# A change to a kernel

A Trainium2 kernel in Tile for eight cores. Each change is traced through the code before it is run; then its result is given, and at the end why.

## The inputs

From the reference program:

~~~python
D_MODEL = 1024
BATCH = 1
SEQ = 1024
DEPTH = 1
CHUNK = 128
GM_GROUPS = 8
GM_WIDTH = 512
GM_GROUP_DIM = GM_WIDTH // GM_GROUPS
N_HEADS = 8
N_KV_HEADS = 2
HEAD_DIM = 64
Q_PER_KV = N_HEADS // N_KV_HEADS
Q_WIDTH = N_HEADS * HEAD_DIM
KV_WIDTH = N_KV_HEADS * HEAD_DIM
WINDOW = 128
BLOCK = 128
N_BRANCH = 2
D_FF = ((-(-8 * D_MODEL // 3) + 255) // 256) * 256
IN_WIDTH = 2 * GM_WIDTH + Q_WIDTH + 2 * KV_WIDTH + N_BRANCH * D_MODEL
N_MOD = 6
EPS = 1e-6
NEG_INF = -1e30
kernel_name = "hybrid_gmlp_swa_alibi_adaln_encoder"
_drawn_inputs = setup_float32
def setup_float32(seed: int = 0) -> dict:
    key = jax.random.key(0)
    ks = jax.random.split(key, 20)
    f32 = jnp.float32
    def nrm(k, shape, scale):
        return jax.random.normal(k, shape, f32) * scale
    def gain(k, shape):
        return 1.0 + 0.02 * jax.random.normal(k, shape, f32)
    L, D = DEPTH, D_MODEL
    return {
        "x": nrm(ks[0], (BATCH, SEQ, D), 1.0),
        "c": nrm(ks[1], (BATCH, D), 1.0),
        "w_ada": nrm(ks[2], (L, D, N_MOD * D), 0.5 * D ** -0.5),
        "b_ada": nrm(ks[3], (L, N_MOD * D), 0.02),
        "norm1_g": gain(ks[4], (L, D)),
        "w_in": nrm(ks[5], (L, D, IN_WIDTH), D ** -0.5),
        "gm_v_g": gain(ks[6], (L, GM_WIDTH)),
        "gm_w_s": nrm(ks[7], (L, GM_GROUPS, CHUNK, CHUNK), CHUNK ** -0.5),
        "gm_b_s": gain(ks[8], (L, GM_GROUPS, CHUNK)),
        "q_norm_g": gain(ks[9], (L, HEAD_DIM)),
        "k_norm_g": gain(ks[10], (L, HEAD_DIM)),
        "attn_sink": nrm(ks[11], (L, N_HEADS), 0.5),
        "w_a": nrm(ks[12], (L, GM_WIDTH, D), GM_WIDTH ** -0.5),
        "w_b": nrm(ks[13], (L, Q_WIDTH, D), Q_WIDTH ** -0.5),
        "w_o": nrm(ks[14], (L, D, D), D ** -0.5),
        "norm2_g": gain(ks[15], (L, D)),
        "w_ffn_in": nrm(ks[16], (L, D, 2 * D_FF), D ** -0.5),
        "w_ffn_out": nrm(ks[17], (L, D_FF, D), D_FF ** -0.5),
    }
def setup_float32(seed=0):
    import zlib
    import numpy as np
    out = dict(_drawn_inputs(seed))
    spreads = {}
    factors = {'b_ada': 2.792,
     'norm1_g': 8.0,
     'gm_v_g': 8.0,
     'gm_b_s': 8.0,
     'q_norm_g': 8.0,
     'k_norm_g': 8.0,
     'attn_sink': 8.0,
     'norm2_g': 8.0}
    for name, (base, spread) in spreads.items():
        noise = np.random.default_rng([zlib.crc32(name.encode()), seed]).standard_normal(out[name].shape)
        drawn = base * np.exp(spread * noise) if base else spread * noise
        out[name] = __import__('jax').numpy.asarray(drawn.astype(out[name].dtype))
    for name, factor in factors.items():
        out[name] = (out[name] * factor).astype(out[name].dtype)
    return out
def setup_inputs():
    return {k: jnp.asarray(v).astype(jnp.bfloat16) for k, v in setup_float32(0).items()}
~~~

## The kernel

This version passes the check below.

~~~python
import numpy as np
import ml_dtypes
import concourse.bass as bass
import concourse.tile as tile
from concourse import mybir
from concourse.masks import make_identity
from concourse.replica_groups import logical_to_physical_core_id as l2p
from concourse.libnrt import get_dma_mask_from_physical, CoreAddress
F32 = mybir.dt.float32
BF = mybir.dt.bfloat16
ALU = mybir.AluOpType
AF = mybir.ActivationFunctionType
ET = mybir.EngineType
MUL, ADD, MIN, POW = ALU.mult, ALU.add, ALU.min, ALU.pow
EPS = 1e-6
NFT = 11
PIECES = ((0, 0, 2), (0, 2, 2), (1, 0, 1), (1, 1, 1), (1, 2, 1), (1, 3, 1))
def input_shard_spec():
    return {
        "x": (None, ("core_a", "core_b"), None),
        "c": (None, ("core_a", "core_b", "hbm")),
        "w_ada": (None, ("core_a", "core_b", "hbm"), None),
        "gm_v_g": (None, "hbm"),
        "gm_w_s": (None, "hbm", None, None),
        "gm_b_s": (None, "hbm", None),
        "attn_sink": (None, "hbm"),
        "w_a": (None, None, "hbm"),
        "w_b": (None, None, "hbm"),
        "w_o": (None, "hbm", None),
        "w_ffn_out": (None, "hbm", None),
    }
def route(arm, dst_rank):
    base = arm.logical - arm.logical % 8
    to = l2p(base + dst_rank, arm.node_id_4)
    a = CoreAddress.from_physical(to)
    return dict(pid=a.pnc, routing_id=a.rid, dma_engine_mask=get_dma_mask_from_physical(arm.pa.phys, to))
def bias_table():
    tab = np.zeros((8, 128, 768), np.float32)
    for b in range(8):
        p0 = b - b % 2
        sc = 1.0 if b % 2 == 0 else 1.0 / 16
        q = np.arange(128)[:, None]
        s = np.arange(128)[None, :]
        for i in range(2):
            for kk in range(3):
                kb, qb = p0 - 1 + i + kk, p0 + i
                dist = np.abs(kb * 128 + s - qb * 128 - q)
                ok = (dist <= 128) & (0 <= kb < 8)
                tab[b, :, i * 384 + kk * 128:i * 384 + kk * 128 + 128] = np.where(ok, dist * sc, 1e30)
    return tab.reshape(1024, 768).astype(ml_dtypes.bfloat16)
def kernel(tc, ins, outs):
    nc = tc.nc
    V, S, G, PE, SP = nc.vector, nc.scalar, nc.gpsimd, nc.tensor, nc.sync
    out = outs[0]
    tab = nc.inline_tensor(bias_table(), name="bias_base")
    g2d = nc.dram_tensor("g2d", [1024], F32)
    loads = []
    def after(d, other):
        tc.add_manual_dep(d.ins, other.ins.name, mybir.DependencyInfo(mybir.DependencyClass.Sync, mybir.DependencyReason.DATA), reason="queue depth")
    def load(dst, src, depth=3, dep=None):
        d = SP.dma_start(out=dst, in_=src)
        if dep is not None:
            after(d, dep)
        elif depth and len(loads) >= depth:
            after(d, loads[-depth])
        loads.append(d)
        return d
    def small(dst, src):
        SP.dma_start(out=dst, in_=src)
    with tc.sbuf_pool(name="sb", bufs=1) as sb, tc.sbuf_pool(name="wk", bufs=2) as wk, \
            tc.psum_pool(name="ps", bufs=8) as pp, \
            tc.manual_schedule(engines={ET.PE, ET.DVE, ET.Activation, ET.Pool, ET.SP}):
        def T(name, shape, dt=BF, on=None):
            return sb.tile(shape, dt, name=name, tag=on or name)
        def bank(shape, dt=F32):
            return pp.tile(shape, dt, name="bank", tag="bank")
        cs = T("cs", [128, 1]); ada1 = T("ada1", [128, 2048]); ada2 = T("ada2", [128, 4096])
        xs = T("xs", [128, 2, 1024])
        wqkv = T("wqkv", [128, 8, 384]); wv = T("wv", [128, 8, 256]); wu = T("wu", [128, 8, 256])
        wga = T("wga", [128, 8, 512]); wgb = T("wgb", [128, 8, 512])
        ws = T("ws", [128, 4, 128]); wsT = T("wsT", [128, 4, 128])
        base = T("base", [128, 768]); bias = T("bias", [128, 4, 768])
        wa = T("wa", [128, 4, 512]); wb = T("wb", [128, 4, 512]); wo = T("wo", [128, 4, 1024])
        wfi = [T(f"wfi{c}", [128, 2, 8, 512]) for c in range(2)]
        wfos = []
        pack = T("pack", [64, 128]); packq = T("packq", [2, 128]); sink = T("sink", [128, 4]); vgain = T("vgain", [128, 256])
        bsb = T("bsb", [128, 2, 128])
        all1 = T("all1", [128, 8, 16], F32); all2 = T("all2", [128, 8, 32], F32)
        kv = T("kv", [128, 4, 192])
        svx = T("svx", [128, 2], F32); svr = T("svr", [128, 2], F32)
        ina = T("ina", [128, 2, 2, 128]); inb = T("inb", [128, 2, 2, 128])
        inar = T("inar", [128, 2, 2, 128]); inbr = T("inbr", [128, 2, 2, 128])
        prx = T("prx", [128, 2, 8, 128])
        erx = T("erx", [128, 2, 512])
        gat = [T(f"gat{q}", [128, 4, n, 2, 128]) for q, (blk, g0, n) in enumerate(PIECES)]
        xT = T("xT", [128, 2, 8, 128]); hT = T("hT", [128, 8, 256])
        w_ada = ins["w_ada"][0]
        small(ada1[:, 0:1024], w_ada[:, 0:1024])
        small(cs[:], ins["c"][0, :].unsqueeze(1))
        small(ada1[:, 1024:2048], w_ada[:, 1024:2048])
        nhalf = T("nhalf", [128, 12], F32)
        V.memset(nhalf[:], -0.5)
        tiny = T("tiny", [128, 1], F32)
        S.activation(tiny[:], nhalf[:, 0:1], AF.Gelu_apprx_tanh)
        row = lambda nm: ins[nm][0, :].rearrange("(k p) -> k p", p=128)
        G.dma_start(out=pack[0:48, :], in_=row("b_ada"))
        for i in range(2):
            SP.dma_start(out=xs[:, i, :], in_=ins["x"][0, i * 128:i * 128 + 128, :])
        pid = SP.partition_id()
        h = pid % 2
        w_in = ins["w_in"][0].rearrange("(k p) n -> p k n", p=128)
        load(wqkv[:, 0:2, 0:256], w_in[:, 0:2, bass.ds(1024 + h * 256, 256)], depth=0)
        def load_kv(k0, dep=None):
            for j in (0, 1):
                load(wqkv[:, k0:k0 + 4, 256 + j * 64:320 + j * 64], w_in[:, k0:k0 + 4, bass.ds(1536 + j * 128 + h * 64, 64)], depth=0, dep=dep)
        warm = T("warm", [128, 512])
        V.memset(warm[:], 0.0)
        ones = T("ones", [128, 1])
        V.memset(ones[:], 1.0)
        oneb = T("oneb", [128, 128])
        V.memset(oneb[:], 1.0)
        idf = T("idf", [128, 128], F32); idb = T("idb", [128, 128])
        make_identity(nc, idf[:])
        G.dma_start(out=pack[56:64, :], in_=row("norm2_g"))
        after(S.dma_start(out=pack[48:56, :], in_=row("norm1_g")), V.tensor_copy(idb[:], idf[:]))
        wt = bank([128, 512])
        def heat(n, dst=None):
            for _ in range(n):
                PE.matmul(dst or wt[:], warm[:, 0:128], warm[:, 0:384] if dst else warm[:], start=True, stop=True)
        hq = PE.partition_id() % 2
        hd = V.partition_id() % 2
        heat(4)
        with tc.collective(replica_groups=[list(range(8))], sems=24,
                           shared_outs=[t[:] for t in (all1, all2, svr, inar, inbr, prx, erx, *gat)] + [kv[:, 0, :], kv[:, 3, :]]) as cc:
            sem = list(cc.sems)
            hp = G.partition_id() % 2
            nsem = [0]
            def newsem():
                nsem[0] += 1
                return sem[nsem[0] - 1]
            def p2p(*pairs, wait=True):
                ss = [newsem()] * len(pairs)
                for arm in tc.SwitchCoreId([ET.Pool], n=128):
                    for (dst, src), s in zip(pairs, ss):
                        cc.remote_dma(dst, src, remote_sem=s, **route(arm, arm.logical % 8 ^ 1))
                def got():
                    cc.wait_inc(ss[0], 16 * len(pairs), acquire=[dst for dst, _ in pairs])
                return got() if wait else got
            def hops(arm, src_rank):
                return bin(get_dma_mask_from_physical(l2p(arm.logical - arm.logical % 8 + src_rank, arm.node_id_4), arm.pa.phys)).count("1")
            th = T("th", [128, 1], F32); thc = T("thc", [128, 1], F32); cb = T("cb", [128, 1])
            S.activation(th[:], cs[:], AF.Tanh, scale=0.5)
            V.tensor_scalar(thc[:], th[:], 0.5, 0.5, MUL, ADD)
            V.tensor_tensor(cb[:], thc[:], cs[:], MUL)
            xh = T("xh", [128, 2, 1024])
            ss = T("ssx", [128, 2, 2], F32); sm = T("smx", [128, 2], F32); rs = T("rsx", [128, 2], F32)
            def sumsq(i):
                S.activation(xh[:, i, 0:512], xs[:, i, 0:512], AF.Square, scale=1.0 / 32, accum_out=ss[:, i, 0:1])
                V.tensor_tensor_reduce(xh[:, i, 512:1024], xs[:, i, 512:1024], xs[:, i, 512:1024], 1.0 / 1024, EPS, MUL, ADD, accum_out=ss[:, i, 1:2])
            def rstd(i):
                V.tensor_tensor(sm[:, i:i + 1], ss[:, i, 0:1], ss[:, i, 1:2], ADD)
                G.tensor_tensor(rs[:, i:i + 1], sm[:, i:i + 1], nhalf[:, 0:1], POW)
            xr = [bank([128, 8, 128], BF) for _ in range(2)]
            xp = bank([128, 8, 128], BF)
            xq = [bank([128, 3, 128]) for _ in range(3)]
            dgx = T("dgx", [128, 128])
            def xtrans(dst, src, i):
                for k in range(8):
                    PE.transpose(dst[:, k, :], src[:, i, k * 128:k * 128 + 128], idb[:])
            def gemv(w, n, m=None):
                m = m or bank([128, n])
                for j in range(n):
                    PE.matmul(m[:, j:j + 1], w[:, j * 128:j * 128 + 128], cb[:], start=True, stop=True)
                return m
            def spread(m, every, n, name):
                part = T("gm" + name, [128, n], F32)
                d = V.tensor_copy(part[:], m[:])
                sm_ = newsem()
                inc = cc.remote_dma_broadcast_einops(every[:], part[:], remote_sem=sm_, repeat="R p f -> S p R f")
                return d, lambda: cc.wait_inc(sm_, inc, acquire=[every[:]])
            def gather_mod(every, n, bias_, name):
                t = T("md" + name, [128, n], F32)
                V.tensor_reduce(t[:], every[:].rearrange("p r f -> p f r"), mybir.AxisListType.X, ADD)
                V.tensor_tensor(t[:], t[:], bias_, ADD)
                return t
            m1 = gemv(ada1, 16, wt[:, 0:16])
            sent1, got1 = spread(m1, all1, 16, "1")
            sumsq(0)
            heat(2, xq[0][:])
            xtrans(xr[0], xs, 0)
            pk = wt[:, 64:128]
            PE.matmul(pk, pack[:], idb[0:64, 0:64], start=True, stop=True)
            rstd(0)
            sumsq(1)
            xtrans(xr[1], xs, 1)
            heat(2, xq[0][:])
            vec = T("vec", [128, 64], F32)
            rstd(1)
            V.tensor_scalar(xh[:, 0, 0:512], xs[:, 0, 0:512], rs[:, 0:1], None, MUL)
            V.tensor_copy(vec[:], pk)
            heat(2)
            S.activation(xh[:, 0, 512:1024], xs[:, 0, 512:1024], AF.Copy, scale=rs[:, 0:1])
            xtrans(xp, xh, 0)
            got1()
            for i, nm in enumerate(("q_norm_g", "k_norm_g")):
                G.dma_start(out=packq[i:i + 1, :].rearrange("p (d n) -> p d n", d=2), in_=ins[nm][0:1, :].unsqueeze(1).to_broadcast([1, 2, 64]))
            G.dma_start(out=sink[:], in_=ins["attn_sink"][0, :].partition_broadcast(128))
            load(wqkv[:, 2:4, 0:256], w_in[:, 2:4, bass.ds(1024 + h * 256, 256)], dep=sent1)
            load_kv(0)
            load(wqkv[:, 4:8, 0:256], w_in[:, 4:8, bass.ds(1024 + h * 256, 256)], depth=0)
            load_kv(4)
            load(wv[:, 0:4, :], w_in[:, 0:4, bass.ds(512 + h * 256, 256)], depth=0)
            load(base[:], tab[bass.ds(pid * 128, 128), :], depth=0)
            load(wv[:, 4:8, :], w_in[:, 4:8, bass.ds(512 + h * 256, 256)], depth=5)
            load(wu[:, 0:4, :], w_in[:, 0:4, bass.ds(h * 256, 256)], depth=5)
            load(wu[:, 4:8, :], w_in[:, 4:8, bass.ds(h * 256, 256)], depth=5)
            smalls = []
            smalls.append((vgain[:], ins["gm_v_g"][0, :].partition_broadcast(128)))
            for par in (0, 1):
                smalls.append((bsb[par * 64:par * 64 + 64, :, :], ins["gm_b_s"][0].rearrange("(gp par) t -> par gp t", par=2)[par].partition_broadcast(64)))
            for w, col in ((wga, 1792), (wgb, 2816)):
                for k0 in (0, 2, 4, 6):
                    load(w[:, k0:k0 + 2, :], w_in[:, k0:k0 + 2, bass.ds(col + h * 512, 512)], depth=4 if w is wga else 3)
                    if smalls and w is wgb:
                        small(*smalls.pop(0))
                if w is wga:
                    load(ws[:], ins["gm_w_s"][0].rearrange("g t s -> t g s"))
            for k in range(0, 4096, 1024):
                load(ada2[:, k:k + 1024], w_ada[:, 2048 + k:3072 + k])
            for w, nm in ((wa, "w_a"), (wb, "w_b")):
                r = ins[nm][0]
                load(w[:, 0:2, :], r[bass.ds(h * 256, 256), :].rearrange("(k p) n -> p k n", p=128))
                load(w[:, 2:4, :], r[bass.ds(256 - h * 256, 256), :].rearrange("(k p) n -> p k n", p=128))
            for k in range(4):
                load(wo[:, k, :], ins["w_o"][0, k * 128:k * 128 + 128, :])
            w_fi = ins["w_ffn_in"][0].rearrange("(k p) n -> p k n", p=128)
            fi = lambda gu, c: w_fi[:, :, bass.ds(h * 1408 + gu * 2816 + c * 512, 512 if c < 2 else 384)]
            def load_fi(c):
                for k0 in (0, 2, 4, 6):
                    for gu in (0, 1):
                        load(wfi[c][:, gu, k0:k0 + 2, :], fi(gu, c)[:, k0:k0 + 2, :])
            def load_fi2():
                for gu, on in enumerate(("ada2", "wqkv")):
                    w = T(f"wfi2{gu}", [128, 8, 384], on=on)
                    wfi2.append(w)
                    for k0, k1 in ((0, 3), (3, 6), (6, 8)):
                        load(w[:, k0:k1, :], fi(gu, 2)[:, k0:k1, :])
            wfi2 = []
            def load_fo():
                places = ((0, 2, "xs"), (2, 2, "xh"), (4, 2, "ada1"), (6, 2, "wv"), (8, 2, "wu"), (10, 1, "hT"))
                for half in range(2):
                    if half:
                        for side, off in ((0, h), (1, 1 - h)):
                            small(gt2[:, side, :, :].unsqueeze(1), g2d[:].rearrange("(g hh c) -> hh g c", hh=2, c=128)[bass.ds(off, 1)].partition_broadcast(128))
                    for i, (f0, nf, on) in enumerate(places):
                        if half == 0:
                            w = T(f"wfo{f0}", [128, 2, nf, 512], on=on)
                            wfos.extend((w, f) for f in range(nf))
                        w = wfos[f0][0]
                        src = ins["w_ffn_out"][0, f0 * 128:(f0 + nf) * 128, half * 512:half * 512 + 512]
                        load(w[:, half, :, :], src.rearrange("(f p) n -> p f n", p=128))
            load_fi(0)
            load_fi(1)
            md1 = gather_mod(all1, 16, vec[:, 0:16], "1")
            V.tensor_scalar(dgx[:], idb[:], rs[:, 1:2], None, MUL)
            sh1 = md1[:, 0:8]
            a1 = T("a1", [128, 8], F32)
            V.scalar_tensor_tensor(a1[:], md1[:, 8:16], 1.0, vec[:, 48:56], ADD, MUL)
            for k in range(8):
                PE.matmul(xq[k // 3][:, k % 3, :], xs[:, 1, k * 128:k * 128 + 128], dgx[:], start=True, stop=True)
            for i, k in [(0, k) for k in range(8)] + [(1, 6), (1, 7)]:
                src = xp[:, k, :] if i == 0 else xq[2][:, k - 6, :]
                V.tensor_scalar(hT[:, k, i * 128:i * 128 + 128], src, a1[:, k:k + 1], sh1[:, k:k + 1], MUL, ADD)
            for k in range(6):
                S.activation(hT[:, k, 128:256], xq[k // 3][:, k % 3, :], AF.Identity, bias=sh1[:, k:k + 1], scale=a1[:, k:k + 1])
            S.activation(xT[:, 0, :, :], xr[0][:], AF.Copy)
            A = [bank([128, 384]) for _ in range(2)]
            VP = bank([128, 2, 256])
            def z_mm(out_, k, i, w):
                PE.matmul(out_, hT[:, k, i * 128:i * 128 + 128], w, start=k == 0, stop=k == 7)
            for k, i in [(0, 0), (1, 0)] + [(k + 2 * (1 - i), i) for k in range(6) for i in (1, 0)] + [(6, 1), (7, 1)]:
                z_mm(A[i][:], k, i, wqkv[:, k, :])
            uT = T("uT", [128, 2, 256])
            up = bank([128, 2, 256])
            qk = T("qk", [128, 2, 6, 64])
            ssk = T("ssk", [128, 2], F32); rk = T("rk", [128, 2], F32)
            ssq = T("ssq", [128, 2, 4], F32); rq = T("rq", [128, 2, 4], F32)
            gv = T("gv", [128, 2, 256]); vh = T("vh", [128, 2, 256])
            sqk = wk.tile([128, 2, 64], F32, name="sqk", bufs=1)
            sqq = [wk.tile([128, 4, 64], F32, name="sqq") for _ in range(2)]
            for i in range(2):
                S.activation(sqk[:, i, :], A[i][:, 256:320], AF.Square, scale=0.125, accum_out=ssk[:, i:i + 1])
            for i in range(2):
                S.activation(sqq[i][:], A[i][:, 0:256], AF.Square, scale=0.125)
            for i in range(2):
                S.activation(kv[:, 1 + i, 128:192], A[i][:, 320:384], AF.Copy)
            for j in range(4):
                V.tensor_scalar(bias[:, j, :], base[:], 2.0 ** -(j + 1), None, MUL)
            l2 = T("l2", [128, 4, 385], F32)
            gqk = T("gqk", [128, 1], F32)
            pkq = bank([128, 2], BF)
            PE.transpose(pkq[:], packq[:], idb[0:2, 0:2])
            vecq = T("vecq", [128, 2], F32)
            V.tensor_copy(vecq[:], pkq[:])
            V.scalar_tensor_tensor(gqk[:], vecq[:, 0:1], -0.125, vecq[:, 1:2], MUL, MUL)
            V.tensor_scalar(ssk[:], ssk[:], EPS, None, ADD)
            G.tensor_tensor(rk[:], ssk[:], nhalf[:, 0:2], POW)
            nsink = T("nsink", [128, 4], F32)
            V.tensor_scalar(nsink[:], sink[:], -1.0, None, MUL)
            for i in range(2):
                V.tensor_reduce(ssq[:, i, :], sqq[i][:], mybir.AxisListType.X, ADD)
            V.tensor_scalar(qk[:, 0, 4:6, :], A[0][:, 256:320].unsqueeze(1).to_broadcast([128, 2, 64]), rk[:, 0:1], None, MUL)
            V.tensor_scalar(ssq[:], ssq[:], EPS, None, ADD)
            V.tensor_scalar(qk[:, 1, 4:6, :], A[1][:, 256:320].unsqueeze(1).to_broadcast([128, 2, 64]), rk[:, 1:2], None, MUL)
            for i in range(2):
                G.tensor_tensor(rq[:, i, :], ssq[:, i, :], nhalf[:, 0:4], POW)
            for j in range(4):
                V.tensor_copy(l2[:, j, 384:385], nsink[:, j:j + 1])
            S.activation(xT[:, 1, :, :], xr[1][:], AF.Copy)
            tk = bank([128, 2, 128], BF)
            for i in range(2):
                for k in range(8):
                    if (i, k) == (1, 7):
                        for i2 in range(2):
                            PE.transpose(tk[:, i2, :], qk[:, i2, 4:6, :].rearrange("p a b -> p (a b)"), idb[:])
                    z_mm(VP[:, i, :], k, i, wv[:, k, :])
            def u_mm(t, k):
                PE.matmul(up[:, t, :], wu[:, k, t * 128:t * 128 + 128], hT[:, k, :], start=k == 0, stop=k == 7)
            V.tensor_copy(kv[:, 1:3, 0:128], tk[:])
            sh = newsem()
            for arm in tc.SwitchCoreId([ET.Pool], n=128):
                r = arm.logical % 8
                cc.remote_dma(kv[:, 3, :], kv[:, 1, :], remote_sem=sh, **route(arm, (r + 6) % 8))
                cc.remote_dma(kv[:, 0, :], kv[:, 2, :], remote_sem=sh, **route(arm, (r + 2) % 8))
                cc.wait_inc(sh, hops(arm, (r + 6) % 8) + hops(arm, (r + 2) % 8), acquire=[kv[:, 0, :], kv[:, 3, :]])
            S.activation(gv[:], VP[:], AF.Gelu_apprx_tanh)
            def vss(i):
                V.tensor_tensor_reduce(vh[:, i, :], gv[:, i, :], gv[:, i, :], 1.0, 0.0, MUL, ADD, accum_out=svx[:, i:i + 1])
            qT = T("qT", [128, 2, 2, 128])
            tq = bank([128, 2, 2, 128], BF)
            def qmul(i):
                V.tensor_tensor(qk[:, i, 0:4, :], A[i][:, 0:256].rearrange("p (a b) -> p a b", b=64), rq[:, i, :].unsqueeze(2).to_broadcast([128, 4, 64]), MUL)
            def qtrans(i):
                for hh in range(2):
                    PE.transpose(tq[:, i, hh, :], qk[:, i, 2 * hh:2 * hh + 2, :].rearrange("p a b -> p (a b)"), idb[:])
            def qevac(i):
                V.tensor_scalar(qT[:, i, :, :], tq[:, i, :, :], gqk[:, 0:1], None, MUL)
            qmul(0)
            for t in range(2):
                for k in range(8):
                    if (t, k) == (1, 4):
                        qtrans(0)
                    u_mm(t, k)
            vss(0)
            qevac(0)
            vss(1)
            got_sv = p2p((svr[:], svx[:]), wait=False)
            qmul(1)
            S.activation(uT[:], up[:], AF.Gelu_apprx_tanh)
            S.activation(tiny[:], nhalf[:, 0:1], AF.Exp)
            got_sv()
            tg = [T("tga", [128, 2, 4, 128]), T("tgb", [128, 2, 4, 128])]
            def gate_mm(s, blk, gp=None, ts=range(4)):
                w = (wga, wgb)[s]
                gp = gp or bank([128, 4, 128])
                for t in ts:
                    for k in range(8):
                        PE.matmul(gp[:, t, :], w[:, k, t * 128:t * 128 + 128], hT[:, k, blk * 128:blk * 128 + 128], start=k == 0, stop=k == 7)
                return gp
            def gate(s, blk, gp=None, t0=0):
                S.activation(tg[s][:, blk, t0:4, :], (gp or gate_mm(s, blk))[:, t0:4, :], AF.Tanh, scale=0.5)
            svt = T("svt", [128, 2], F32); rv = T("rv", [128, 2], F32)
            pr = T("pr", [128, 2, 4, 385])
            mn = T("mn", [128, 2, 4], F32); den = T("den", [128, 2, 4], F32); rd = T("rd", [128, 2, 4], F32)
            pT = T("pT", [128, 2, 3, 4, 128])
            Ls = {}
            def logit(i, j):
                L = bank([128, 384])
                p0 = (j % 2) * 64
                PE.matmul(L[:], qT[p0:p0 + 64, i, j // 2, :], kv[p0:p0 + 64, i:i + 3, 0:128], start=True, stop=True)
                Ls[i, j] = L
            def smax(i, j):
                V.tensor_tensor_reduce(l2[:, j, 0:384], Ls[i, j][:], bias[:, j, i * 384:i * 384 + 384], 1.0, nsink[:, j:j + 1], ADD, MIN, accum_out=mn[:, i, j:j + 1])
                S.activation(pr[:, i, j, :], l2[:, j, :], AF.Exp, bias=mn[:, i, j:j + 1], scale=-1.0, accum_out=den[:, i, j:j + 1])
            def sdiv(i, j):
                V.reciprocal(rd[:, i, j:j + 1], den[:, i, j:j + 1])
                V.tensor_scalar(pr[:, i, j, 0:384], pr[:, i, j, 0:384], rd[:, i, j:j + 1], None, MUL)
            def ptrans(i):
                tps = []
                for hh in range(2):
                    tp = bank([128, 2, 3, 128], BF)
                    for jj in range(2):
                        for kb in range(3):
                            PE.transpose(tp[:, jj, kb, :], pr[:, i, 2 * hh + jj, kb * 128:kb * 128 + 128], idb[:])
                    tps.append(tp)
                return tps
            def pevac(i, hh, tps, eng):
                dst = pT[:, i, :, 2 * hh:2 * hh + 2, :].rearrange("p k j q -> p j k q")
                if eng is V:
                    V.tensor_copy(dst, tps[hh][:])
                else:
                    S.activation(dst, tps[hh][:], AF.Copy)
            def av_mm(i):
                O = bank([128, 2, 128])
                for par in range(2):
                    for kb in range(3):
                        PE.matmul(O[par * 64:par * 64 + 64, :, :], kv[:, i + kb, 128:192], pT[:, i, kb, par::2, :], start=kb == 0, stop=kb == 2)
                return O
            def av_send(i, O):
                V.tensor_copy(inb[:, i, :, :], O[:])
                return p2p((inbr[:, i, :, :], inb[:, i, :, :]), wait=False)
            ma = T("ma", [128, 2, 4, 128])
            mT = T("mT", [128, 2, 4, 128])
            def merge_mm(s, blk, t0, n):
                w, own, rcv = ((wa, ina, inar), (wb, inb, inbr))[s]
                ab = bank([128, n, 128])
                for t in range(n):
                    for k in range(4):
                        rhs = own[:, blk, k, :] if k < 2 else rcv[:, blk, k - 2, :]
                        PE.matmul(ab[:, t, :], w[:, k, (t0 + t) * 128:(t0 + t + 1) * 128], rhs, start=k == 0, stop=k == 3)
                return ab
            def merge_v(s, blk, t0, n, ab):
                dst = (ma, mT)[s][:, blk, t0:t0 + n, :]
                V.scalar_tensor_tensor(dst, tg[s][:, blk, t0:t0 + n, :], 1.0, ab[:], ADD, MUL)
                if s == 1:
                    V.tensor_tensor(dst, dst, ma[:, blk, t0:t0 + n, :], ADD)
            def merge(s, blk):
                n = 4 if s == 0 else 2
                for t0 in range(0, 4, n):
                    merge_v(s, blk, t0, n, merge_mm(s, blk, t0, n))
            gp00 = gate_mm(0, 0, ts=(0,))
            for j in range(4):
                logit(0, j)
            qtrans(1)
            smax(0, 0)
            qevac(1)
            gate(0, 0, gate_mm(0, 0, gp00, (1, 2, 3)))
            wsp = bank([128, 4, 128], BF)
            for g in range(4):
                PE.transpose(wsp[:, g, :], ws[:, g, :], idb[:])
            S.activation(wsT[:], wsp[:], AF.Copy)
            logit(1, 0)
            logit(1, 1)
            gp01 = gate_mm(0, 1)
            smax(0, 1)
            V.tensor_tensor(svt[:], svr[:], svx[:], ADD)
            V.tensor_scalar(svt[:], svt[:], 1.0 / 512, EPS, MUL, ADD)
            G.tensor_tensor(rv[:], svt[:], nhalf[:, 0:2], POW)
            smax(0, 2)
            for i in range(2):
                V.scalar_tensor_tensor(vh[:, i, :], gv[:, i, :], rv[:, i:i + 1], vgain[:], MUL, MUL)
            M = bank([128, 2, 2, 128])
            for i in range(2):
                for g in range(4):
                    PE.matmul(M[(g % 2) * 64:(g % 2) * 64 + 64, i, g // 2, :], vh[:, i, g * 64:g * 64 + 64], wsT[:, g, :], start=True, stop=True)
            logit(1, 2)
            logit(1, 3)
            sdiv(0, 0)
            smax(0, 3)
            mix = wk.tile([128, 2, 2, 128], F32, name="mix", bufs=1)
            V.tensor_tensor(mix[:, 1, :, :], M[:, 1, :, :], bsb[:], ADD)
            S.activation(mix[:, 0, :, :], M[:, 0, :, :], AF.Copy)
            G.tensor_tensor(mix[:, 0, :, :], mix[:, 0, :, :], bsb[:], ADD)
            G.tensor_tensor(ina[:, 0, :, :], mix[:, 0, :, :], uT[:, :, 0:128], MUL)
            sdiv(0, 1)
            V.tensor_tensor(ina[:, 1, :, :], mix[:, 1, :, :], uT[:, :, 128:256], MUL)
            got_ina = p2p((inar[:], ina[:]), wait=False)
            gate(0, 1, gp01)
            gp10 = gate_mm(1, 0)
            smax(1, 0)
            sdiv(0, 2)
            sdiv(0, 3)
            smax(1, 1)
            gate(1, 0, gp10)
            tps = ptrans(0)
            m2 = gemv(ada2, 32)
            sdiv(1, 0)
            pevac(0, 0, tps, V)
            pevac(0, 1, tps, S)
            smax(1, 2)
            _, got2 = spread(m2, all2, 32, "2")
            got_ina()
            sdiv(1, 1)
            gp11 = gate_mm(1, 1, ts=(0, 1))
            smax(1, 3)
            O = av_mm(0)
            got_b0 = av_send(0, O)
            S.activation(tg[1][:, 1, 0:2, :], gp11[:, 0:2, :], AF.Tanh, scale=0.5)
            sdiv(1, 2)
            got2()
            sdiv(1, 3)
            merge(0, 0)
            tps = ptrans(1)
            pevac(1, 0, tps, V)
            pevac(1, 1, tps, S)
            merge(0, 1)
            got_b0()
            merge_v(1, 0, 0, 2, merge_mm(1, 0, 0, 2))
            O = av_mm(1)
            got_b1 = av_send(1, O)
            merge_v(1, 0, 2, 2, merge_mm(1, 0, 2, 2))
            got_b1()
            md2 = gather_mod(all2, 32, vec[:, 16:48], "2")
            gt1h = T("gt1h", [128, 8], F32); a2 = T("a2", [128, 8], F32)
            sh2 = md2[:, 8:16]
            V.tensor_scalar(gt1h[:], md2[:, 0:8], 0.5, None, MUL)
            V.scalar_tensor_tensor(a2[:], md2[:, 16:24], 1.0, vec[:, 56:64], ADD, MUL)
            gt2 = T("gt2", [128, 2, 4, 128], F32, on="l2")
            load_fi2()
            SP.dma_start(out=g2d[:].rearrange("(d p) -> p d", p=128), in_=md2[:, 24:32])
            load_fo()
            ptx = T("ptx", [128, 2, 8, 128])
            x1 = T("x1", [128, 2, 8, 128], on="wga")
            xa = T("xa", [128, 2, 8, 129], on="pr")
            hx = T("hx", [128, 2, 8, 129], on="pT")
            x1b = T("x1b", [128, 2, 4, 128])
            V.tensor_copy(xa[:, 0, :, 128], sh2)
            V.tensor_copy(hx[:, 0, :, 128], sh2)
            def wout(blk):
                po = [bank([128, 4, 128]) for _ in range(2)]
                for k0 in (0, 2):
                    for half in range(2):
                        for d in range(4):
                            for k in (k0, k0 + 1):
                                PE.matmul(po[half][:, d, :], wo[:, k, (half * 4 + d) * 128:(half * 4 + d + 1) * 128], mT[:, blk, k, :], start=k == 0 and d == 0, stop=k == 3 and d == 3)
                return po
            def wpost(blk, po):
                V.tensor_tensor(ptx[:, blk, 0:4, :], po[0][:], gt1h[:, 0:4].unsqueeze(2).to_broadcast([128, 4, 128]), MUL)
                for d in range(4, 8):
                    S.activation(ptx[:, blk, d, :], po[1][:, d - 4, :], AF.Copy, scale=gt1h[:, d:d + 1])
                p2p(*[(prx[:, blk, hf * 4:hf * 4 + 4, :], ptx[:, blk, hf * 4:hf * 4 + 4, :]) for hf in range(2)])
            rst = [T(f"rst{b}", [128, 128], F32) for b in range(2)]
            sq1s = []
            lo, hi = slice(0, 4), slice(4, 8)
            def xadd(blk, sl):
                V.tensor_tensor(x1[:, blk, sl, :], ptx[:, blk, sl, :], xT[:, blk, sl, :], ADD)
            def xsum(blk, sl):
                V.tensor_tensor(x1[:, blk, sl, :], x1[:, blk, sl, :], prx[:, blk, sl, :], ADD)
            def xa_s(blk):
                for d in range(4, 8):
                    S.activation(xa[:, blk, d, 0:128], x1[:, blk, d, :], AF.Copy, scale=a2[:, d:d + 1])
            def xa_v(blk):
                for d in range(4):
                    V.tensor_scalar(xa[:, blk, d, 0:128], x1[:, blk, d, :], a2[:, d:d + 1], None, MUL)
            def square(blk):
                sq1 = wk.tile([128, 8, 128], BF, name="sq1")
                sq1s.append(sq1)
                if blk == 0:
                    V.tensor_tensor(sq1[:, lo, :], x1[:, blk, lo, :], x1[:, blk, lo, :], MUL)
                    S.activation(sq1[:, hi, :], x1[:, blk, hi, :], AF.Square)
                else:
                    S.activation(sq1[:], x1[:, blk, :, :], AF.Square)
            def own_cols(blk):
                G.tensor_copy(x1b[:, blk, :, :].unsqueeze(1), x1[:, blk, :, :].rearrange("p (g hh) t -> p hh g t", hh=2)[:, bass.ds(hp, 1), :, :])
            def stats(blk):
                st = bank([128, 1])
                for d in range(8):
                    PE.matmul(st[:], sq1s[blk][:, d, :], ones[:], start=d == 0, stop=d == 7)
                ms = wk.tile([128, 1], F32, name="ms2"); r2 = wk.tile([128, 1], F32, name="r2")
                V.tensor_scalar(ms[:], st[:], 1.0 / 1024, EPS, MUL, ADD)
                G.tensor_tensor(r2[:], ms[:], nhalf[:, 0:1], POW)
                return r2
            def spread_rows(blk, r2):
                dg = wk.tile([128, 128], BF, name="dg")
                V.tensor_scalar(dg[:], idb[:], r2[:, 0:1], None, MUL)
                rp = bank([128, 128])
                PE.matmul(rp[:], oneb[:], dg[:], start=True, stop=True)
                return rp
            def norm(blk, sl):
                V.tensor_tensor(hx[:, blk, sl, 0:128], xa[:, blk, sl, 0:128], rst[blk][:].unsqueeze(1).to_broadcast([128, 4, 128]), MUL)
            act = T("act", [128, 2, NFT, 128], on="bias")
            def ffn_in(blk, p, raw=False):
                n = 129 - blk
                gu = bank([128, 2, n])
                for s in range(2):
                    w = wfi[p // 4][:, s, :, :] if p < 8 else wfi2[s]
                    for k in range(8):
                        PE.matmul(gu[:, s, :], w[:, k, (p % 4) * 128:(p % 4) * 128 + 128], (xa if raw else hx)[:, blk, k, 0:n], start=k == 0, stop=k == 7)
                return gu
            shift = T("shift", [128, NFT, 2], F32)
            todo = []
            def finish(keep=0):
                while len(todo) > keep:
                    blk, p, u, bu, sg = todo.pop(0)
                    V.scalar_tensor_tensor(act[:, blk, p, :], u, bu, sg[:], ADD, MUL)
            def ffn_act(blk, p, gu, raw=False):
                sg = wk.tile([128, 128], F32, name="sg", bufs=4)
                if blk == 0:
                    V.tensor_copy(shift[:, p, :].unsqueeze(2), gu[:, :, 128:129])
                g, u = gu[:, 0, 0:128], gu[:, 1, 0:128]
                if raw:
                    gr = wk.tile([128, 2, 128], F32, name="gr", bufs=3)
                    V.tensor_tensor(gr[:], gu[:, :, 0:128], rst[blk][:].unsqueeze(1).to_broadcast([128, 2, 128]), MUL)
                    g, u = gr[:, 0, :], gr[:, 1, :]
                S.activation(sg[:], g, AF.Silu, bias=shift[:, p, 0:1])
                todo.append((blk, p, u, shift[:, p, 1:2], sg))
                finish(1)
            def residual(blk):
                tx = bank([128, 4, 128], BF)
                for d in range(4):
                    PE.transpose(tx[:, d, :], x1b[:, blk, d, :], idb[:])
                S.activation(x1t[:, blk, :], tx[:].rearrange("p a b -> p (a b)"), AF.Copy)
            def mm(blk, g0, n, other, op=None):
                side = 1 - hq if other else hq
                op = op or bank([128, n * 128])
                for f in range(NFT):
                    w, j = wfos[f]
                    cols = w[:, g0 // 2, j, :].rearrange("p (g hh c) -> p hh g c", g=2, hh=2)[:, bass.ds(side, 1), g0 % 2:g0 % 2 + n, :]
                    PE.matmul(op[:], act[:, blk, f, :], cols, start=f == 0, stop=f == NFT - 1)
                return op
            def ffn_out_other(blk, later=False):
                sends = []
                for g0 in (0, 2):
                    op = mm(blk, g0, 2, True)
                    sl = slice(g0 * 128, g0 * 128 + 256)
                    last = V.tensor_tensor(etx[:, blk, sl], op[:], gt2[:, 1, g0:g0 + 2, :].rearrange("p g c -> p (g c)"), MUL)
                    pair = erx[:, blk, sl], etx[:, blk, sl]
                    if later:
                        sends.append((newsem(), *pair))
                        cc.wait_inc(sends[-1][0], 16, acquire=[pair[0]])
                    else:
                        p2p(pair)
                return last, sends
            wso = [T("wso0", [128, 2, NFT, 128], on="wgb"), T("wso1", [128, 2, NFT, 128], on="wo")]
            def prescale(eng, side, g, f0):
                w = wfos[f0][0]
                nf = min(2, NFT - f0)
                cols = w[:, g // 2, :, :].rearrange("p f (g hh c) -> p hh g f c", g=2, hh=2)[:, bass.ds(side, 1), g % 2, :, :]
                eng.tensor_tensor(wso[g // 2][:, g % 2, f0:f0 + nf, :].unsqueeze(1), cols, gt2[:, 0, g, :].unsqueeze(1).unsqueeze(1).to_broadcast([128, 1, nf, 128]), MUL)
            def ffn_out_own(blk, sends=()):
                mine = [(q, newsem(), g0, n) for q, (b, g0, n) in enumerate(PIECES) if b == blk]
                ops = [bank([128, n * 128]) for q, s, g0, n in mine]
                if blk == 0:
                    for op, (q, s, g0, n) in zip(ops, mine):
                        mm(blk, g0, n, False, op)
                else:
                    for op, (q, s, g0, n) in zip(ops, mine):
                        for f in range(NFT):
                            PE.matmul(op[:], act[:, blk, f, :], wso[g0 // 2][:, g0 % 2, f, :], start=f == 0, stop=f == NFT - 1)
                bs = wk.tile([128, 4, 128], F32, name="bs", bufs=1)
                wide = lambda ap, g0, n: ap[:, g0 * 128:(g0 + n) * 128].rearrange("p (g c) -> p g c", c=128)
                def rest(g0, n):
                    V.tensor_tensor(bs[:, g0:g0 + n, :], wide(erx[:, blk, :], g0, n), wide(x1t[:, blk, :], g0, n), ADD)
                def scale(i):
                    q, s, g0, n = mine[i]
                    tm = wk.tile([128, 2, 128], F32, name="tm")
                    V.tensor_tensor(tm[:, 0:n, :], wide(ops[i], 0, n), gt2[:, 0, g0:g0 + n, :], MUL)
                    return lambda: V.tensor_tensor(gat[q][:, 0, :, 0, :], tm[:, 0:n, :], bs[:, g0:g0 + n, :], ADD)
                if blk == 0:
                    for i in range(2):
                        rest(i * 2, 2)
                        scale(i)()
                else:
                    for q, s, g0, n in mine:
                        if g0 % 2 == 0:
                            rest(g0, 1)
                            rest(g0 + 1, 1)
                        V.tensor_tensor(gat[q][:, 0, :, 0, :], wide(ops[g0], 0, n), bs[:, g0:g0 + n, :], ADD)
                for arm in tc.SwitchCoreId([ET.Pool], n=128):
                    r = arm.logical % 8
                    for s, dst, src in sends:
                        cc.remote_dma(dst, src, remote_sem=s, **route(arm, r ^ 1))
                    for q, s, g0, n in mine:
                        if r:
                            for j in range(n):
                                cc.remote_dma(gat[q][:, r // 2, j, r % 2, :], gat[q][:, 0, j, 0, :], remote_sem=s, **route(arm, 0))
                        else:
                            cc.wait_inc(s, n * sum(hops(arm, o) for o in range(1, 8)), acquire=[gat[q][:]])
                return mine
            def store(mine, dep=None):
                for q, s, g0, n in mine:
                    rows = out[0].rearrange("(a b p) c -> b p a c", b=2, p=128)[PIECES[q][0]]
                    for j in range(n):
                        for r0, r1 in ((0, 4),) if q else ((0, 2), (2, 4)):
                            d = SP.dma_start(out=rows[:, r0:r1, (g0 + j) * 256:(g0 + j + 1) * 256], in_=gat[q][:, r0:r1, j, :, :].rearrange("p a hh c -> p a (hh c)"), cond=pid < 1)
                            if dep is not None:
                                after(d, dep)
            wpost(0, wout(0))
            merge_v(1, 1, 0, 2, merge_mm(1, 1, 0, 2))
            xadd(0, lo)
            gate(1, 1, gate_mm(1, 1, gp11, (2, 3)), 2)
            S.activation(tiny[:], nhalf[:, 0:1], AF.Silu)
            xadd(0, hi)
            merge_v(1, 1, 2, 2, merge_mm(1, 1, 2, 2))
            xsum(0, hi)
            xa_s(0)
            xsum(0, lo)
            xa_v(0)
            wpost(1, wout(1))
            own_cols(0)
            x1t = T("x1t", [128, 2, 512], on="tga")
            etx = T("etx", [128, 2, 512], on="tgb")
            xadd(1, lo)
            square(0)
            raw = {}
            for p in (0, 1):
                raw[0, p] = ffn_in(0, p, True)
            r2 = stats(0)
            xadd(1, hi)
            raw[0, 2] = ffn_in(0, 2, True)
            raw[0, 3] = ffn_in(0, 3, True)
            rp = spread_rows(0, r2)
            xsum(1, hi)
            xa_s(1)
            S.activation(rst[0][:], rp[:], AF.Copy)
            xsum(1, lo)
            xa_v(1)
            square(1)
            residual(0)
            own_cols(1)
            for p in (0, 1):
                raw[1, p] = ffn_in(1, p, True)
            for p in (0, 1, 2):
                ffn_act(0, p, raw[0, p], True)
            r2 = stats(1)
            norm(0, lo)
            raw[1, 2] = ffn_in(1, 2, True)
            raw[1, 3] = ffn_in(1, 3, True)
            rp = spread_rows(1, r2)
            S.activation(rst[1][:], rp[:], AF.Copy)
            norm(0, hi)
            ffn_act(0, 3, raw[0, 3], True)
            for p in range(4):
                ffn_act(1, p, raw[1, p], True)
                ffn_act(0, p + 4, ffn_in(0, p + 4))
                if p == 1:
                    norm(1, lo)
                    norm(1, hi)
            for p in range(4, 8):
                ffn_act(1, p, ffn_in(1, p))
            residual(1)
            for g in range(3):
                for f0 in range(0, NFT, 2):
                    prescale(G, hp, g, f0)
            for p in range(8, NFT):
                ffn_act(0, p, ffn_in(0, p))
                if p > 8:
                    prescale(V, hd, 3, p * 2 - 18)
            gu = ffn_in(1, 8)
            finish()
            ffn_out_other(0)
            ffn_act(1, 8, gu)
            prescale(V, hd, 3, 4)
            mine = ffn_out_own(0)
            store(mine[:1])
            prescale(V, hd, 3, 6)
            prescale(V, hd, 3, 8)
            for p in range(9, NFT):
                ffn_act(1, p, ffn_in(1, p))
                if p == 9:
                    prescale(V, hd, 3, 10)
            finish()
            last, sends = ffn_out_other(1, True)
            store(mine[1:], last)
            store(ffn_out_own(1, sends))
~~~

## The check

Each version is built for the chip and then run in the instruction-level simulator with its race detector on. The run must end, and the outputs must be finite and agree with the reference within bounds. A version can fail by a data race, a semaphore race, a deadlock, NaN or inf, wrong values, a read of memory that it has not written, or a refusal by the build. The simulator fills memory that was never written with NaN and refuses most reads of bytes that still belong to an earlier tile. Tile gives a tile its slot at its first write; tiles of one tag take their slots in the order in which the code first writes them, while other ready work may be reordered; a deadlock over slots is found when the kernel is built.

## Change 1, to the kernel above

~~~diff
--- before.py
+++ after.py
@@ -104,10 +104,10 @@
         S.activation(tiny[:], nhalf[:, 0:1], AF.Gelu_apprx_tanh)
         row = lambda nm: ins[nm][0, :].rearrange("(k p) -> k p", p=128)
         G.dma_start(out=pack[0:48, :], in_=row("b_ada"))
-        for i in range(2):
-            SP.dma_start(out=xs[:, i, :], in_=ins["x"][0, i * 128:i * 128 + 128, :])
+        small(xs[:, 0, :], ins["x"][0, 0:128, :])
         pid = SP.partition_id()
         h = pid % 2
+        small(xs[:, 1, :], ins["x"][0, 128:256, :])
         w_in = ins["w_in"][0].rearrange("(k p) n -> p k n", p=128)
         load(wqkv[:, 0:2, 0:256], w_in[:, 0:2, bass.ds(1024 + h * 256, 256)], depth=0)
         def load_kv(k0, dep=None):
@@ -153,13 +153,12 @@
             V.tensor_scalar(thc[:], th[:], 0.5, 0.5, MUL, ADD)
             V.tensor_tensor(cb[:], thc[:], cs[:], MUL)
             xh = T("xh", [128, 2, 1024])
-            ss = T("ssx", [128, 2, 2], F32); sm = T("smx", [128, 2], F32); rs = T("rsx", [128, 2], F32)
+            ss = T("ssx", [128, 2, 2], F32); rs = T("rsx", [128, 2], F32)
             def sumsq(i):
                 S.activation(xh[:, i, 0:512], xs[:, i, 0:512], AF.Square, scale=1.0 / 32, accum_out=ss[:, i, 0:1])
                 V.tensor_tensor_reduce(xh[:, i, 512:1024], xs[:, i, 512:1024], xs[:, i, 512:1024], 1.0 / 1024, EPS, MUL, ADD, accum_out=ss[:, i, 1:2])
             def rstd(i):
-                V.tensor_tensor(sm[:, i:i + 1], ss[:, i, 0:1], ss[:, i, 1:2], ADD)
-                G.tensor_tensor(rs[:, i:i + 1], sm[:, i:i + 1], nhalf[:, 0:1], POW)
+                G.tensor_scalar(rs[:, i:i + 1], ss[:, i, 0:1], ss[:, i, 1:2], -0.5, ADD, POW)
             xr = [bank([128, 8, 128], BF) for _ in range(2)]
             xp = bank([128, 8, 128], BF)
             xq = [bank([128, 3, 128]) for _ in range(3)]
@@ -181,6 +180,8 @@
             def gather_mod(every, n, bias_, name):
                 t = T("md" + name, [128, n], F32)
                 V.tensor_reduce(t[:], every[:].rearrange("p r f -> p f r"), mybir.AxisListType.X, ADD)
+                if name == "1":
+                    V.tensor_copy(vec[:], pk)
                 V.tensor_tensor(t[:], t[:], bias_, ADD)
                 return t
             m1 = gemv(ada1, 16, wt[:, 0:16])
@@ -196,10 +197,9 @@
             heat(2, xq[0][:])
             vec = T("vec", [128, 64], F32)
             rstd(1)
-            V.tensor_scalar(xh[:, 0, 0:512], xs[:, 0, 0:512], rs[:, 0:1], None, MUL)
-            V.tensor_copy(vec[:], pk)
-            heat(2)
-            S.activation(xh[:, 0, 512:1024], xs[:, 0, 512:1024], AF.Copy, scale=rs[:, 0:1])
+            V.tensor_scalar(xh[:, 0, 0:640], xs[:, 0, 0:640], rs[:, 0:1], None, MUL)
+            heat(1)
+            S.activation(xh[:, 0, 640:1024], xs[:, 0, 640:1024], AF.Copy, scale=rs[:, 0:1])
             xtrans(xp, xh, 0)
             got1()
             for i, nm in enumerate(("q_norm_g", "k_norm_g")):
~~~

### Trace

1. The hunks, in the diff's order.
 a. The `xs` loop becomes two `small(...)` calls; the second comes after `pid = SP.partition_id()` and `h = pid % 2`. Buffer `xs`, SP queue.
 b. Tile `sm` ("smx", [128, 2] F32) goes; `rstd(i)` becomes one `G.tensor_scalar` on `ss` and `rs`.
 c. `gather_mod` gains `V.tensor_copy(vec[:], pk)` for `name == "1"`.
 d. The old `V.tensor_copy(vec[:], pk)` goes; the scaling of `xh[:, 0]` is split at column 640 instead of 512; `heat(2)` becomes `heat(1)`.
 No semaphore or pool tag is added; the PSUM tile concerned is `wt`.

2. Hunk a. `small` issues `SP.dma_start(out=dst, in_=src)`. Row block 0 writes `xs[:, 0, :]` from x rows 0..127, block 1 writes `xs[:, 1, :]` from rows 128..255. These are the same 128 by 1024 extents as the loop gave. The first reader is `sumsq(0)`, then `xtrans(xr[0], xs, 0)`, then `sumsq(1)`, all later in the program. `small` does not append to `loads`, so the depth counts are unchanged. Reading the partition id does not touch `xs`. This closes on `small(xs[:, 1, :], ins["x"][0, 128:256, :])`.

3. Hunk b, arithmetic. Was EPS inside the sum before? `sumsq` gives `ss[:, i, 0]` as the sum of squares of columns 0..511 over 1024 (scale 1/32 squared), and `ss[:, i, 1]` as EPS plus the sum over columns 512..1023 times 1/1024. The old code added the two and raised to `nhalf` = -0.5. The new code computes (`ss[:, i, 0:1]` ADD `ss[:, i, 1:2]`) POW -0.5. For i = 0 and i = 1 the value is the same.

4. Hunk b, operands. Input, output and pointer scalar are all [128, 1] F32 in SBUF, and -0.5 is an immediate. GpSimd may not touch PSUM, and nothing here lies in PSUM. POW on this engine was used with `tensor_tensor` already; for a mixed pointer and immediate on GpSimd `tensor_scalar` the Trainium skill does not give a rule against or for it. A small doubt over the build stays open. The two writers of `ss` (Scalar and Vector accumulators) precede the read in the program, and Tile places the waits. No later line names `sm`: `spread` uses `sm_` and `stats` uses `ms`. `nhalf` keeps its other readers.

5. Hunk d, the split. `V.tensor_scalar(xh[:, 0, 0:640], ...)` and `S.activation(xh[:, 0, 640:1024], ...)` cover 640 + 384 = 1024 columns. The earlier scratch writes to `xh[:, 0]` were Scalar on 0..511 and Vector on 512..1023. Both new writes now cross those earlier outputs only as ordered rewrites: Vector over Scalar's 0..511 and over its own 512..639, Scalar over Vector's 640..1023. Tile tracks both tile accesses, and both earlier instructions are needed for `rs` anyway, through `ss`. `xtrans(xp, xh, 0)` reads after both. No column is missed.

6. Hunk c, names. `gather_mod` reads `vec` and `pk` as names of the enclosing function. `pk = wt[:, 64:128]` and `vec = T("vec", [128, 64], F32)` are both assigned before `md1 = gather_mod(all1, 16, vec[:, 0:16], "1")`. The argument `vec[:, 0:16]` is only an access pattern; its bytes are read by the `V.tensor_tensor(t[:], t[:], bias_, ADD)` that follows the copy. Between the old place and the call, no printed line reads `vec`. The remaining readers, `a1`, `md2` and `a2`, come later. So `vec` is written before every read.

7. Hunk c, the source. Who writes `wt[:, 64:128]` between the transpose of `pack` and the new copy? The writer of the wanted data is `PE.matmul(pk, pack[:], idb[0:64, 0:64], start=True, stop=True)`. PE lines after it, in order:
 - `xtrans(xr[1], xs, 1)`: writes `xr[1]`.
 - `heat(2, xq[0][:])`: `dst` is given, so it writes `xq[0]`.
 - `heat(1)`: `dst` is None, so the output is `dst or wt[:]`, which is `wt[:]`, and the moving operand is `warm[:]`, 512 columns.
 - `xtrans(xp, xh, 0)`: writes `xp`.
 - then the call to `gather_mod`.

8. What does `heat(1)` leave there? `wt = bank([128, 512])` is 512 fp32, one whole 2 KiB bank. The matmul has `start=True`, 128 columns of `warm` as stationary and 512 as moving, so it covers all 128 partitions and columns 0..511. `V.memset(warm[:], 0.0)` makes every product zero. By the Trainium skill's page on PSUM, a matmul with the first flag overwrites its output elements. Columns 64..127, the transposed `pack`, become 0.0.

9. Could the copy still run before `heat(1)`? In program order the matmul now precedes the copy, so Tile records a read after write on `wt`: the copy waits for the matmul. Before the change the copy stood ahead of `heat(2)`, and the dependence ran the other way, protecting `pk`. PE is under `manual_schedule`, and the dependence follows the traced order in any case. On every schedule `vec` takes zeros.

10. Is the other content of `wt` hurt? `m1` lies in `wt[:, 0:16]` and is copied to `part` inside `spread`, before `heat(1)`. That use closes on `d = V.tensor_copy(part[:], m[:])`.

11. Slots of tag "bank". First writes run `wt`, `xq[0]`, `xr[0]`, `xr[1]`, `xp`, `xq[1]`, `xq[2]`, `A[0]`: eight. `A[1]` is the ninth and needs a release. The last access of `wt` is now the Vector copy in `gather_mod`. It waits for `got1()`'s data through the preceding reduce and for `heat(1)`; neither depends on `A`. Vector reaches it before the `hT` lines. No cycle arises.

12. Effects of zeros. `vec[:, 0:16]` and `vec[:, 16:48]` drop `b_ada`, whose scale is 0.02 times 2.792. `a1` is `(md1 + 1) * vec[:, 48:56]`, hence 0, where the inputs have `norm1_g` near 8. `a2` is likewise 0. So `hT` loses x altogether and holds only `sh1`, and `xa` is 0 apart from the shift column.

13. Does that give NaN? `ssk` and `ssq` have EPS added before POW, and so has `svt`; `stats` squares `x1`, not `xa`, and adds EPS. `den` includes the sink column and the `mn` shift, so it is positive. Everything stays finite, and there is no unwritten read, since `heat(1)` did write those bytes.

14. Ranking. The certain fault is step 8: `heat(1)` zeroes `pk` before the moved copy reads it, so both norm gains and the adaLN bias vanish. It is finite and far from the reference. The build doubt of step 4 is only possible. The forecast is wrong values.

Verdict before the run: it gives wrong values (chance of passing: 2 in 100).

### Result

The version was refused by the build.

~~~text
AssertionError: tensor_scalar on nc.gpsimd: op0=add and op1=pow must each be one of bypass, add, subtract, mult, max, min, is_equal, is_gt, is_ge, is_le, is_lt, the Pool engine's TENSOR_SCALAR op set (neuron-cc: NCC_IXCG966 "Instruction engine check failed (Pool)"; a bit-vector op pair is a Vector-engine-only form there, NCC_IBIR766). not_equal and the bit-vector ops run on nc.vector.tensor_scalar; divide, pow, mod and abs_max on neither engine's tensor_scalar
~~~

## Trying a fix

The message names `tensor_scalar` on the Pool engine with op0=add and op1=pow. Its list of allowed ops has add but no pow, and pow runs on neither engine's `tensor_scalar`. The line is the new one in `rstd(i)`, which is refused when first traced by `rstd(0)`. Moving it to Vector would not help. Two `G.tensor_tensor` calls do: ADD the halves of `ss` into `rs`, then POW in place with `nhalf`; both ops already stand on GpSimd, and `sm` stays gone. The refusal hid step 8's fault: `heat(1)` has no `dst`, so it overwrites all 512 columns of `wt` with zeros, `pk` in 64..127 included, before the moved copy. The repair must keep `pk` intact until then; `xq[0]` as target keeps both the heating and the later copy.

~~~diff
--- before.py
+++ after.py
@@ -159,5 +159,6 @@
                 V.tensor_tensor_reduce(xh[:, i, 512:1024], xs[:, i, 512:1024], xs[:, i, 512:1024], 1.0 / 1024, EPS, MUL, ADD, accum_out=ss[:, i, 1:2])
             def rstd(i):
-                G.tensor_scalar(rs[:, i:i + 1], ss[:, i, 0:1], ss[:, i, 1:2], -0.5, ADD, POW)
+                G.tensor_tensor(rs[:, i:i + 1], ss[:, i, 0:1], ss[:, i, 1:2], ADD)
+                G.tensor_tensor(rs[:, i:i + 1], rs[:, i:i + 1], nhalf[:, 0:1], POW)
             xr = [bank([128, 8, 128], BF) for _ in range(2)]
             xp = bank([128, 8, 128], BF)
@@ -199,5 +200,5 @@
             rstd(1)
             V.tensor_scalar(xh[:, 0, 0:640], xs[:, 0, 0:640], rs[:, 0:1], None, MUL)
-            heat(1)
+            heat(1, xq[0][:])
             S.activation(xh[:, 0, 640:1024], xs[:, 0, 640:1024], AF.Copy, scale=rs[:, 0:1])
             xtrans(xp, xh, 0)
~~~

Both Pool ops have accepted precedents: the `mix` ADD, also in place, and the old POW. Each partition reads only its own sum, and Tile orders the pair. `heat(1, xq[0][:])` writes 384 zeros that nothing reads before the `start=True` matmuls overwrite them. `pk` then survives until `vec` is copied, and the `wt` slot is free before `A[1]` without a cycle. No space is added. A small risk remains in the later release of `wt`. Chance of passing: 93 in 100.

The patched version passed the check.

The pass confirms that the two `G.tensor_tensor` calls are accepted and that, with both edits in, the values agree; the patched version was not run on a chip. The patch cures the refusal and, by the code, the zeroed `pk`, though no run tested the `heat(1, xq[0][:])` edit alone. It gives up the single fused Pool instruction and the last 128 of that matmul's 512 columns. The add stays off Vector.

## Why change 1 failed

The rule that decides the case is an engine's op set for one instruction, and it comes from the message. Before the change, Vector did the add and the Pool engine raised to the power through `tensor_tensor`, so the refused form did not arise. The second fault rests on the PSUM page of the Trainium skill: a matmul with the first flag overwrites its outputs. The old copy protected `pk` by standing ahead of `heat(2)`.

On a chip. The build refuses this version, so no program exists and nothing reaches a chip.

The trace in hindsight. Step 4 went wrong. It looked for a rule on the mix of a pointer and an immediate, noted that POW was used with `tensor_tensor` already, and left a small doubt. The scalar kinds were not the issue; the op in that instruction was. The printed kernel gave a hint: every POW in it goes through `G.tensor_tensor` against columns of `nhalf`, a tile filled with -0.5, while `V.tensor_scalar` appears only with MUL and ADD. That is no proof; the op set itself is in the message.

Step 14 then ranked a run-time fault above a build question, though a refusal is met first, so the forecast of wrong values names the wrong kind of failure.

Steps 7 to 9 hold by the code, but no run shows their fault, since the build refused the failing version and the patched version no longer has it. There the moved copy stays where the change put it, and the heating matmul writes `xq[0]` instead. Step 11 also holds: slots go by first write, and `heat(2, xq[0][:])` writes `xq[0]` before `xtrans(xr[0], xs, 0)` writes `xr[0]`, although `xr[0]` is created first.

To carry over. When a change fuses two instructions into one, check that the new instruction accepts each ALU op on that engine; POW being accepted by GpSimd `tensor_tensor` says nothing about `tensor_scalar`. A refusal by the build is met before any fault that needs a run, so a doubt over legality is to be settled first. A run-time fault already found by reading still has to be mended in the same repair.
